# A change to a kernel

A Trainium2 kernel in Tile for eight cores. Each change is traced through the code before it is run; then its result is given, and at the end why.

## The inputs

From the reference program:

~~~python
D_MODEL = 1024
BATCH = 1
SEQ = 1024
DEPTH = 1
CHUNK = 64
EPS = 1e-6
GDN_HEADS = 8
GDN_DK = 64
GDN_DV = 64
CONV_K = 4
GDN_QK = GDN_HEADS * GDN_DK
GDN_V = GDN_HEADS * GDN_DV
GDN_CONV_W = 2 * GDN_QK + GDN_V
FOX_HEADS = 8
FOX_DH = 64
FOX_W = FOX_HEADS * FOX_DH
Q_BLOCK = 128
N_BRANCH = 2
SPLIT_SIZES = (GDN_CONV_W, GDN_V, GDN_HEADS, GDN_HEADS,
               FOX_W, FOX_W, FOX_W, FOX_W, FOX_HEADS,
               N_BRANCH * D_MODEL)
D_IN = sum(SPLIT_SIZES)
kernel_name = "hybrid_gdn_fox_gated_merge"
_drawn_inputs = setup_float32
def setup_float32(seed: int = 0) -> dict:
    key = jax.random.key(0)
    ks = jax.random.split(key, 20)
    f32 = jnp.float32
    nrm = lambda k, shape, scale: jax.random.normal(k, shape, f32) * scale
    gain = lambda k, shape: 1.0 + 0.02 * jax.random.normal(k, shape, f32)
    dt = jnp.exp(jax.random.uniform(ks[5], (DEPTH, GDN_HEADS), f32,
                                    math_log(0.001), math_log(0.1)))
    return {
        'x': jax.random.normal(ks[0], (BATCH, SEQ, D_MODEL), f32),
        'norm_w': gain(ks[1], (DEPTH, D_MODEL)),
        'w_in': nrm(ks[2], (DEPTH, D_MODEL, D_IN), D_MODEL ** -0.5),
        'gate_b': nrm(ks[3], (DEPTH, N_BRANCH * D_MODEL), 0.02),
        'conv_w': nrm(ks[4], (DEPTH, CONV_K, GDN_CONV_W), CONV_K ** -0.5),
        'a_log': jnp.log(jax.random.uniform(ks[6], (DEPTH, GDN_HEADS), f32, 1.0, 16.0)),
        'dt_bias': dt + jnp.log(-jnp.expm1(-dt)),
        'gdn_norm_w': gain(ks[7], (DEPTH, GDN_DV)),
        'f_bias': 2.0 + 0.1 * jax.random.normal(ks[8], (DEPTH, FOX_HEADS), f32),
        'fox_qn_w': gain(ks[9], (DEPTH, FOX_DH)),
        'fox_kn_w': gain(ks[10], (DEPTH, FOX_DH)),
        'fox_on_w': gain(ks[11], (DEPTH, FOX_DH)),
        'w_up_gdn': nrm(ks[12], (DEPTH, GDN_V, D_MODEL), GDN_V ** -0.5),
        'w_up_fox': nrm(ks[13], (DEPTH, FOX_W, D_MODEL), FOX_W ** -0.5),
        'w_out': nrm(ks[14], (DEPTH, D_MODEL, D_MODEL), D_MODEL ** -0.5),
        'final_norm_w': gain(ks[15], (D_MODEL,)),
    }
def setup_float32(seed=0):
    import zlib
    import numpy as np
    out = dict(_drawn_inputs(seed))
    spreads = {}
    factors = {'norm_w': 3.235,
     'gate_b': 8.0,
     'gdn_norm_w': 8.0,
     'f_bias': 3.153,
     'fox_qn_w': 8.0,
     'fox_kn_w': 8.0,
     'fox_on_w': 8.0,
     'final_norm_w': 2.86}
    for name, (base, spread) in spreads.items():
        noise = np.random.default_rng([zlib.crc32(name.encode()), seed]).standard_normal(out[name].shape)
        drawn = base * np.exp(spread * noise) if base else spread * noise
        out[name] = __import__('jax').numpy.asarray(drawn.astype(out[name].dtype))
    for name, factor in factors.items():
        out[name] = (out[name] * factor).astype(out[name].dtype)
    return out
def setup_inputs():
    return {k: jnp.asarray(v).astype(jnp.bfloat16) for k, v in setup_float32(0).items()}
~~~

## The kernel

This version passes the check below.

~~~python
import contextlib
import numpy as np
import concourse.bass as bass
from concourse.libnrt import get_dma_mask_from_physical
from concourse.replica_groups import PhysicalAddress, logical_to_physical_core_id
from concourse import mybir
F32 = mybir.dt.float32
F16 = mybir.dt.float16
BF = mybir.dt.bfloat16
ALU = mybir.AluOpType
ACT = mybir.ActivationFunctionType
AX = mybir.AxisListType
P = 128
NT = 8
S = 1024
D = 1024
EPS = 1e-6
LEVELS = [2, 4, 8, 16, 32, 64]
MLEVELS = [1, 2, 4, 8, 16]
EXPTANH = "exp_and_others"
LNEXP = "natural_log_exp_and_others"
ALL8 = [list(range(8))]
def input_shard_spec():
    c8 = ("core_a", "core_b", "hbm")
    return {"x": (None, c8, None), "a_log": (None, c8), "dt_bias": (None, c8), "f_bias": (None, c8)}
def _consts16():
    k = np.arange(P)[:, None]
    f = np.arange(P)[None, :]
    cols = {}
    parts = []
    def add(name, a):
        cols[name] = (sum(p.shape[1] for p in parts), a.shape[1])
        parts.append(a.astype(np.float32))
    for b in MLEVELS:
        add("m%d" % b, -1.0 * (((k // b) % 2 == 0) & (f // b == k // b + 1)))
    add("aq", np.where(k == 64, 64.0, np.where(k == 65, 1.0, 0.0)))
    add("ak", np.where(k == 96, 64.0, np.where(k == 97, 1.0, 0.0)))
    return cols, np.concatenate(parts, 1).astype(np.float16)
def kernel(tc, ins, outs):
    nc = tc.nc
    out = outs[0]
    c16cols, c16np = _consts16()
    identd = nc.inline_tensor(np.concatenate([np.eye(P), np.triu(np.ones((P, P)))], 1).astype(np.float16), name="identconst")
    c16d = nc.inline_tensor(c16np, name="c16const")
    w_in = ins["w_in"]
    V = nc.vector
    A = nc.scalar
    G = nc.gpsimd
    T = nc.tensor
    def dep(a, b, sync=False):
        cls = mybir.DependencyClass.Sync if sync else mybir.DependencyClass.NoSync
        tc.add_manual_dep(a.ins, b.ins.name, mybir.DependencyInfo(cls, mybir.DependencyReason.DATA), reason="order")
    with contextlib.ExitStack() as es:
        es.enter_context(nc.allow_non_contiguous_dma("strided weight slices"))
        es.enter_context(nc.allow_low_precision("fp16 operands"))
        cst = es.enter_context(tc.sbuf_pool(name="cst", bufs=1))
        big = es.enter_context(tc.sbuf_pool(name="big", bufs=1))
        wk = es.enter_context(tc.sbuf_pool(name="wk", bufs=2))
        psg = es.enter_context(tc.psum_pool(name="psg", bufs=4))
        psf = es.enter_context(tc.psum_pool(name="psf", bufs=3))
        psw = es.enter_context(tc.psum_pool(name="psw", bufs=1))
        cnt = [0]
        def pt(shape, dt=F32, f=False):
            cnt[0] += 1
            return (psf if f else psg).tile(shape, dt, tag="f" if f else "g", name="ps%d" % cnt[0])
        tags = {"oall": "wgB", "WK": "Y2", "RT": "Y4", "yTG": "Y8", "mg0": "Y16", "mg1": "craw", "ob": "ysq", "fsq": "trig",
                "zf": "wC", "of": "wA", "yTF": "rn", "fwh": "wB", "ho": "y2", "jk0": "QN", "jk1": "rn", "pT": "hT", "yF": "M1"}
        def sb(shape, dt, name, pool=big):
            return pool.tile(shape, dt, name=name, tag=tags.get(name, name))
        def tt(e, o, a, b, op=ALU.mult):
            return e.tensor_tensor(out=o, in0=a, in1=b, op=op)
        def silu2(o, x_, th):
            return V.scalar_tensor_tensor(out=o, in0=th, scalar=1.0, in1=x_, op0=ALU.add, op1=ALU.mult)
        pre0 = A.preload_act_table_set(LNEXP)
        xo = sb([P, D], BF, "xo")
        nc.sync.dma_start(out=xo[:], in_=ins["x"][0])
        ident_t = sb([P, 2 * P], F16, "ident", cst)
        nc.scalar.dma_start(out=ident_t[:], in_=identd[:, :])
        ident = ident_t[:, 0:P]
        tri16 = ident_t[:, P:2 * P]
        normw = sb([P, NT], BF, "normw", cst)
        nc.scalar.dma_start(out=normw[:], in_=ins["norm_w"][0].rearrange("(t p) -> p t", p=P))
        pid_sp = nc.sync.partition_id()
        pid_pl = nc.gpsimd.partition_id()
        wv = w_in[0].rearrange("(t p) c -> p t c", p=P)
        wA = sb([P, NT, 256], BF, "wA")
        wB = sb([P, NT, 128], BF, "wB")
        wC = sb([P, NT, 128], BF, "wC")
        wS = sb([P, NT, 3], BF, "wS")
        def wload(dst, c0, off, w=64, stride=64):
            return nc.sync.dma_start(out=dst[:, :, c0:c0 + w], in_=wv[:, :, bass.ds(pid_sp * stride + off, w)])
        for s in range(2):
            wload(wA, s * 64, 512 * s)
        for i, off in enumerate((2048, 2056, 4112)):
            wload(wS, i, off, 1, 1)
        cw = sb([P, 2, 4], BF, "cw", cst)
        V.memset(cw[:], 0.0)
        cvw = ins["conv_w"][0].rearrange("k c -> c k")
        for s, (lo, g) in enumerate(((0, 0), (64, 0), (0, 1))):
            nc.gpsimd.dma_start(out=cw[lo:lo + 64, g, :], in_=cvw[bass.ds(pid_pl * 64 + 512 * s, 64), :])
        V.memset(cw[64:128, 1, 3:4], 1.0)
        c16 = sb(list(c16np.shape), F16, "c16", cst)
        def c16a(n):
            o, w = c16cols[n]
            return c16[:, o:o + w]
        eps1 = sb([P, 1], F32, "eps1", cst)
        V.memset(eps1[:], EPS)
        epsv = sb([P, 1], F32, "epsv", cst)
        V.memset(epsv[0:64], 256 * EPS)
        V.memset(epsv[64:128], 4 * EPS)
        normf = sb([P, NT], F32, "normf", cst)
        V.tensor_copy(normf[:], normw[:])
        def ln_(o, a, scale=1.0, bias=None):
            return A.activation(out=o, in_=a, func=ACT.Ln, bias=eps1[:] if bias is None else bias, scale=scale)
        def ex_(o, a, scale=-0.5):
            return A.activation(out=o, in_=a, func=ACT.Exp, scale=scale)
        mhalf = sb([P, NT], F32, "mhalf", cst)
        V.memset(mhalf[:], -0.5)
        def rsq_(v, scale, eps):
            V.tensor_scalar(out=v, in0=v, scalar1=scale, scalar2=eps, op0=ALU.mult, op1=ALU.add)
            return G.tensor_tensor(out=v, in0=v, in1=mhalf[:, 0:v.shape[-1]], op=ALU.pow)
        wrm = sb([P, 512], F16, "wrm")
        G.memset(wrm[:], 0.0)
        so2 = sb([P, 2], F32, "so2")
        jk0 = sb([P, 512], BF, "jk0")
        jk1 = sb([P, 512], BF, "jk1")
        A.activation(out=jk0[:], in_=xo[:, 0:512], func=ACT.Square, accum_out=so2[:, 0:1])
        V.scalar_tensor_tensor(out=jk1[:], in0=xo[:, 512:1024], scalar=1.0, in1=xo[:, 512:1024], op0=ALU.mult, op1=ALU.mult, accum_out=so2[:, 1:2])
        so = sb([P, 1], F32, "so")
        tt(V, so[:], so2[:, 0:1], so2[:, 1:2], ALU.add)
        ln_(so[:], so[:], 1.0 / D)
        ex0 = ex_(so[:], so[:])
        dep(ex0, pre0)
        ho = sb([P, D], F16, "ho")
        hTo = [sb([P, 4, P], F16, "hTo%d" % i) for i in range(2)]
        hTt = sb([P, 2, NT, 4, P], F16, "hT")
        hT = [hTt[:, 0], hTt[:, 1]]
        for i in range(2):
            V.tensor_scalar(out=ho[:, i * 512:(i + 1) * 512], in0=xo[:, i * 512:(i + 1) * 512], scalar1=so[:], scalar2=None, op0=ALU.mult)
            p = pt([P, 4, P], F16)
            for k in range(4):
                tr_own = T.transpose(p[:, k], ho[:, (4 * i + k) * P:(4 * i + k + 1) * P], ident)
            own = tt(V, hTo[i][:], p[:], normf[:, 4 * i:4 * i + 4].unsqueeze(2).to_broadcast([P, 4, P]))
        with tc.collective(replica_groups=ALL8, shared_outs=[hTt[:]], sems=2) as cc:
            inc = [cc.remote_dma_broadcast_einops(hT[i], hTo[i][:], remote_sem=cc.sems[i], repeat="R p k f -> S p R k f") for i in range(2)]
            for i in range(2):
                cc.wait_inc(cc.sems[i], inc[i], acquire=[hT[i]])
        wgs = [sb([P, NT, 1024], BF, "wgA"), sb([P, NT, 1024], BF, "wgB")]
        wupF = sb([P, 4, D], BF, "wupF")
        wupG = sb([P, 4, D], BF, "wupG")
        wo = sb([P, NT, D], BF, "wo")
        fw = sb([P, D], BF, "fw")
        gbT = sb([P, P], BF, "gbT", cst)
        V.memset(gbT[:], 0.0)
        late = [nc.sync.dma_start(out=c16[:], in_=c16d[:, :])]
        for s in range(2):
            late.append(wload(wA, 128 + s * 64, 1024 + 512 * s))
        for s in range(2):
            late.append(wload(wB, s * 64, 2064 + 512 * s))
        for s in range(2):
            late.append(wload(wC, s * 64, 3088 + 512 * s))
        late.append(nc.sync.dma_start(out=gbT[0:16, :], in_=ins["gate_b"][0].rearrange("(m p) -> m p", p=P)))
        for h in range(2):
            for i in range(2):
                late.append(nc.sync.dma_start(out=wgs[h][:, 4 * i:4 * i + 4, :], in_=wv[:, 4 * i:4 * i + 4, 4120 + 1024 * h:5144 + 1024 * h]))
        for wt, nm in ((wupF, "w_up_fox"), (wupG, "w_up_gdn")):
            wsrc = ins[nm][0].rearrange("(r g q) d -> r q g d", g=4, q=16)
            for r in range(8):
                late.append(nc.sync.dma_start(out=wt[16 * r:16 * r + 16], in_=wsrc[r]))
            if nm == "w_up_fox":
                for i in range(2):
                    late.append(nc.sync.dma_start(out=wo[:, 4 * i:4 * i + 4], in_=ins["w_out"][0].rearrange("(t p) d -> p t d", p=P)[:, 4 * i:4 * i + 4]))
        late.append(nc.sync.dma_start(out=fw[:], in_=ins["final_norm_w"][:].partition_broadcast(P)))
        dep(late[0], own, sync=True)
        for a, b in zip(late[1:], late[:-1]):
            dep(a, b)
        with tc.issue_after(own.ins):
            ones32 = sb([P, P], F32, "ones32", cst)
            V.memset(ones32[:], 1.0)
            id64 = sb([64, 64], F32, "id64", cst)
            V.tensor_copy(id64[:], ident[0:64, 0:64])
            tri32 = sb([P, P], F32, "tri32", cst)
            V.tensor_copy(tri32[:], tri16)
            sm32 = sb([P, P], F32, "sm32", cst)
            V.tensor_scalar(out=sm32[:], in0=tri16, scalar1=-1.0, scalar2=1.0, op0=ALU.mult, op1=ALU.add)
            cwf = sb([P, 2, 4], F32, "cwf", cst)
            V.tensor_copy(cwf[:], cw[:])
            dg = sb([P, 2, 4, P], F16, "dg")
            for g in range(2):
                for k in range(4):
                    V.tensor_scalar(out=dg[:, g, k], in0=ident, scalar1=cwf[:, g, k:k + 1], scalar2=None, op0=ALU.mult)
            blkb = sb([P, P], BF, "blkb", cst)
            blkm = sb([P, P], BF, "blkm", cst)
            for bt, v0, v1 in ((blkb, 64.0, 1.0), (blkm, 1.0 / 64, 1.0 / 64)):
                V.memset(bt[:], 0.0)
                V.memset(bt[0:64, 0:64], v0)
                V.memset(bt[64:128, 64:128], v1)
            craw = sb([P, 2, 4 + S], F16, "craw")
            V.memset(craw[:, :, 0:4], 0.0)
            KN = sb([P, S], F16, "KN")
            V.memset(KN[:], 0.0)
            Ys = []
            for b in LEVELS:
                yb = sb([P, NT, P], F16, "Y%d" % b)
                V.memset(yb[:], 0.0)
                V.tensor_copy(yb[:].rearrange("p t (n two b) -> p t n two b", two=2, b=b)[:, :, :, 1, :],
                              ident.rearrange("p (n two b) -> p n two b", two=2, b=b)[:, :, 1, :].unsqueeze(1).to_broadcast([P, NT, P // (2 * b), b]))
                Ys.append(yb)
            Ms = {}
            for b in MLEVELS:
                Ms[b] = sb([P, NT, P], F16, "M%d" % b)
            kt = sb([P, NT, P], F16, "kt")
            mt = sb([P, NT, P], F16, "mt")
            V.memset(kt[:], 0.0)
            V.memset(mt[:], 0.0)
            vaug = sb([P, NT, 65], F16, "vaug")
            V.memset(vaug[:, :, 64:65], 1.0)
            mx = sb([P, NT, 2], F32, "mx")
            V.memset(mx[:, 0:4, 1:2], -3e38)
            identb = sb([P, P], BF, "identb", cst)
            V.tensor_copy(identb[:], ident)
            ident2 = sb([P, P], BF, "ident2", cst)
            V.tensor_scalar(out=ident2[:], in0=ident, scalar1=2.0, scalar2=None, op0=ALU.mult)
            dti = sb([P, P], F16, "dti", cst)
            tt(V, dti[:], ident, tri16, ALU.subtract)
            mneg_qk = sb([P, P], BF, "mneg_qk", cst)
            V.tensor_scalar(out=mneg_qk[:], in0=dti[:], scalar1=1e30, scalar2=None, op0=ALU.mult)
            mneg_kq = sb([P, P], BF, "mneg_kq", cst)
            V.tensor_scalar(out=mneg_kq[:], in0=tri16, scalar1=1e30, scalar2=-1e30, op0=ALU.mult, op1=ALU.add)
        hp = sb([P, 3], BF, "hp", cst)
        for i, nm in enumerate(("a_log", "dt_bias", "f_bias")):
            nc.scalar.dma_start(out=hp[:, i:i + 1], in_=ins[nm][0].partition_broadcast(P))
        nqk = sb([64, 2], BF, "nqk", cst)
        nc.scalar.dma_start(out=nqk[:, 0:1], in_=ins["fox_qn_w"][0].rearrange("(p o) -> p o", o=1))
        nc.scalar.dma_start(out=nqk[:, 1:2], in_=ins["fox_kn_w"][0].rearrange("(p o) -> p o", o=1))
        nw = sb([P, 2, 64], BF, "nw", cst)
        for i, nm in enumerate(("gdn_norm_w", "fox_on_w")):
            nc.scalar.dma_start(out=nw[:, i, :], in_=ins[nm][0].partition_broadcast(P))
        hpf = sb([P, 3], F32, "hpf", cst)
        V.tensor_copy(hpf[:], hp[:])
        nea = sb([P, 1], F32, "nea", cst)
        A.activation(out=nea[:], in_=hpf[:, 0:1], func=ACT.Exp)
        V.tensor_scalar(out=nea[:], in0=nea[:], scalar1=-1.0, scalar2=None, op0=ALU.mult)
        wqk = sb([P, 1], F32, "wqk", cst)
        V.memset(wqk[:], 1.0)
        V.scalar_tensor_tensor(out=wqk[0:64], in0=nqk[:, 0:1], scalar=0.125, in1=nqk[:, 1:2], op0=ALU.mult, op1=ALU.mult)
        pj = {}
        def proj(nm, w, c0, half):
            for h in range(2):
                if half == 0:
                    pj[nm, h] = pt([P, 4, P], f=(nm != "G1"))
                for kk in range(4):
                    T.matmul(pj[nm, h][:], lhsT=w[:, half * 4 + kk, c0:c0 + P], rhs=hT[half][:, 4 * h:4 * h + 4, kk, :],
                             start=(half == 0 and kk == 0), stop=(half == 1 and kk == 3))
        def evac(nm, g, h, e):
            dst = craw[:, g, 4 + h * 512:4 + (h + 1) * 512]
            src = pj[nm, h][:].rearrange("p a b -> p (a b)")
            return A.copy(dst, src) if e is A else V.tensor_copy(dst, src)
        y2 = sb([P, 2, S], F16, "y2")
        ysq = sb([P, S], BF, "ysq")
        QN = sb([P, S], F16, "QN")
        rn = sb([P, S], F16, "rn")
        def conv(g, h):
            p = pt([P, 512], f=(g == 1))
            for k in range(4):
                T.matmul(p[:], lhsT=dg[:, g, k], rhs=craw[:, g, 1 + k + h * 512:1 + k + h * 512 + 512], start=(k == 0), stop=(k == 3))
            th = wk.tile([P, 512], F32, name="th", tag="w32")
            ta = A.activation(out=th[:], in_=p[:], func=ACT.Tanh, scale=0.5)
            sl = slice(h * 512, (h + 1) * 512)
            silu2(y2[:, g, sl], p[:], th[:])
            if g == 0:
                tt(V, ysq[:, sl], y2[:, 0, sl], y2[:, 0, sl])
            return ta
        pwarm = psw.tile([P, 512], F32, tag="w", name="pwarm")
        for i in range(14):
            dep(T.matmul(pwarm[:], lhsT=ident, rhs=wrm[:], start=True, stop=True), tr_own)
        pbaf = pt([P, NT, 3], f=True)
        proj("G1", wA, 0, 0)
        for t in range(NT):
            for k in range(NT):
                T.matmul(pbaf[:, t], lhsT=hT[k // 4][:, t, k % 4, :], rhs=wS[:, k, :], start=(k == 0), stop=(k == NT - 1))
        proj("G1", wA, 0, 1)
        evac("G1", 0, 0, A)
        evac("G1", 0, 1, V)
        lns = []
        va = sb([P, 3, NT], F32, "va")
        V.tensor_scalar(out=va[:, 0], in0=pbaf[:, :, 0], scalar1=-1.0, scalar2=None, op0=ALU.mult)
        V.tensor_scalar(out=va[:, 1], in0=pbaf[:, :, 1], scalar1=hpf[:, 1:2], scalar2=None, op0=ALU.add)
        V.tensor_scalar(out=va[:, 2], in0=pbaf[:, :, 2], scalar1=hpf[:, 2:3], scalar2=-1.0, op0=ALU.add, op1=ALU.mult)
        e1 = sb([P, 3, NT], F32, "e1")
        V.scalar_tensor_tensor(out=e1[:], in0=va[:], scalar=-1.0, in1=va[:], op0=ALU.mult, op1=ALU.min)
        ex_(e1[:], e1[:], 1.0)
        ln1 = sb([P, 3, NT], F32, "ln1")
        ln0 = ln_(ln1[:], e1[:], bias=1.0)
        dep(ln0, ex0)
        pre_t = A.preload_act_table_set(EXPTANH)
        dep(pre_t, ln0)
        sp = sb([P, 3, NT], F32, "sp")
        V.scalar_tensor_tensor(out=sp[:], in0=va[:], scalar=0.0, in1=ln1[:], op0=ALU.max, op1=ALU.add)
        g8 = sb([P, NT], F32, "g8")
        V.tensor_scalar(out=g8[:], in0=sp[:, 1], scalar1=nea[:], scalar2=None, op0=ALU.mult)
        gsp = sb([P, 2, NT], F16, "gsp")
        V.tensor_scalar(out=gsp[:, 0], in0=g8[:], scalar1=-30000.0, scalar2=None, op0=ALU.max)
        V.scalar_tensor_tensor(out=gsp[:, 1], in0=g8[:], scalar=-30000.0, in1=gsp[:, 0], op0=ALU.max, op1=ALU.subtract)
        lb = sb([P, 2, NT], F32, "lb")
        V.tensor_scalar(out=lb[:, 0], in0=sp[:, 0], scalar1=-1.0, scalar2=None, op0=ALU.mult)
        V.tensor_scalar(out=lb[:, 1], in0=sp[:, 2], scalar1=-1.0, scalar2=None, op0=ALU.mult)
        pg = pt([P, 3, NT], f=True)
        T.matmul(pg[:, 0], lhsT=tri32[:], rhs=g8[:], start=True, stop=True)
        T.matmul(pg[:, 1], lhsT=sm32[:], rhs=g8[:], start=True, stop=True)
        T.matmul(pg[:, 2], lhsT=ones32[:], rhs=g8[:], start=True, stop=True)
        ebias = sb([P, NT], F32, "ebias")
        tt(V, ebias[:], lb[:, 0], pg[:, 0], ALU.subtract)
        tanh1 = [conv(0, h) for h in range(2)]
        pre1 = A.preload_act_table_set(LNEXP)
        for t_ in tanh1:
            dep(t_, pre_t)
            dep(pre1, t_)
        for h in range(2):
            sl = slice(h * 512, (h + 1) * 512)
            p = pt([P, 512])
            T.matmul(p[:], lhsT=blkb[:], rhs=ysq[:, sl], start=True, stop=True)
            rl = wk.tile([P, 512], F32, name="rl", tag="w32")
            lns.append(ln_(rl[:], p[:], bias=epsv[:]))
            ex_(rn[:, sl], rl[:])
            tt(V, KN[0:64, sl], y2[64:128, 0, sl], rn[64:128, sl])
            tt(V, QN[:, sl], y2[:, 0, sl], rn[:, sl])
        EB = sb([P, NT, P], F16, "EB")
        AT = sb([P, NT, P], F16, "AT")
        N = sb([P, NT, P], F16, "N")
        X = sb([P, NT, P], F16, "X")
        U = sb([P, NT, P], F16, "U")
        halves = [slice(0, 4), slice(4, 8)]
        pes = [pt([P, 4, P]) for _ in range(2)]
        pks = [pt([P, 4, P]) for _ in range(2)]
        for h in range(2):
            for t in range(4):
                for i in range(2):
                    T.matmul(pes[h][:, t], lhsT=gsp[:, i, 4 * h + t:4 * h + t + 1].to_broadcast([P, P]), rhs=tri16, start=(i == 0), stop=False)
                T.matmul(pes[h][:, t], lhsT=identb[:], rhs=mneg_kq[:], start=False, stop=True)
            for t in range(4):
                A.activation(out=EB[:, 4 * h + t], in_=pes[h][:, t], func=ACT.Exp, bias=ebias[:, 4 * h + t:4 * h + t + 1])
        for h in range(2):
            for t in range(4):
                ts = slice((4 * h + t) * P, (4 * h + t + 1) * P)
                T.matmul(pks[h][:, t], lhsT=KN[:, ts], rhs=KN[:, ts], start=True, stop=True)
            sl = halves[h]
            tt(V, N[:, sl], pks[h][:], EB[:, sl])
            tt(V, Ms[1][:, sl], N[:, sl], c16a("m1").unsqueeze(1).to_broadcast([P, 4, P]))
            tt(V, U[:, sl], Ms[1][:, sl], ident.unsqueeze(1).to_broadcast([P, 4, P]), ALU.add)
            tt(V, Ms[2][:, sl], N[:, sl], c16a("m2").unsqueeze(1).to_broadcast([P, 4, P]))
        for h in range(2):
            p = pt([P, 4, P], F16)
            for t in range(4):
                x0 = T.transpose(p[:, t], U[:, 4 * h + t], ident)
            A.copy(X[:, halves[h]], p[:])
        for b in (4, 8, 16):
            for h in range(2):
                sl = slice(4 * h, 4 * h + 4)
                tt(V if b == 4 else G, Ms[b][:, sl], N[:, sl], c16a("m%d" % b).unsqueeze(1).to_broadcast([P, 4, P]))
        beta = sb([P, NT], F32, "beta")
        ex_(beta[:], sp[:, 0], -1.0)
        eg = sb([P, 3, NT], F32, "eg")
        ex_(eg[:], pg[:], 1.0)
        eneg = sb([P, NT], F32, "eneg")
        V.tensor_scalar(out=eneg[:], in0=eg[:, 0], scalar1=-1.0, scalar2=None, op0=ALU.mult)
        tt(V, eg[:, 1], eg[:, 1], beta[:])
        VK = sb([P, NT, P], F16, "VK")
        qg = sb([P, NT, 64], F16, "qg")
        ktl = sb([P, NT, 64], F16, "ktl")
        zg = sb([P, NT, 64], F32, "zg")
        tanh2 = []
        glI = sb([64, NT, 64], F32, "glI")
        def bc(a, n=NT):
            return a.unsqueeze(2).to_broadcast([P, n, 64])
        def fill_qk():
            p = pt([P, NT, P], F16, f=True)
            for t in range(NT):
                T.transpose(p[:, t], QN[:, t * P:(t + 1) * P], ident)
            tt(V, qg[:], p[:, :, 0:64], bc(eg[:, 0]))
            tt(V, VK[:, :, 64:128], p[:, :, 64:128], bc(eneg[:]))
            tt(V, ktl[:], p[:, :, 64:128], bc(eg[:, 1]))
        def fill_at(h):
            sl = slice(4 * h, 4 * h + 4)
            p = pt([P, 4, P], f=True)
            for t in range(4):
                ts = slice((4 * h + t) * P, (4 * h + t + 1) * P)
                T.matmul(p[:, t], lhsT=KN[:, ts], rhs=QN[:, ts], start=True, stop=True)
            tt(V, AT[:, sl], p[:], EB[:, sl])
            if h:
                tt(G, glI[:], id64[:].unsqueeze(1).to_broadcast([64, NT, 64]), eg[0:64, 2].unsqueeze(2).to_broadcast([64, NT, 64]))
        def fill_conv():
            tanh2.extend(conv(1, h) for h in range(2))
        def fill_vz():
            p = pt([P, NT, P], F16, f=True)
            for t in range(NT):
                T.transpose(p[:, t], y2[:, 1, t * P:(t + 1) * P], ident)
            A.mul(VK[:, :, 0:64], p[:, :, 0:64], 0.5)
            V.scalar_tensor_tensor(out=zg[:], in0=p[:, :, 64:128], scalar=0.5, in1=nw[:, 0:1].to_broadcast([P, NT, 64]), op0=ALU.mult, op1=ALU.mult)
        proj("G2", wA, 128, 0)
        proj("G2", wA, 128, 1)
        for h in range(2):
            evac("G2", 1, h, V if h else A)
        proj("F1", wB, 0, 0)
        proj("F1", wB, 0, 1)
        QP = sb([P, S], F16, "QP")
        KB = sb([P, S], F16, "KB")
        ptok = sb([P, NT, P], F32, "ptok")
        pres = {}
        def hilo(dst, src, c0):
            V.tensor_scalar(out=dst[:, :, c0], in0=src, scalar1=-1.0 / 64, scalar2=None, op0=ALU.mult)
            r = wk.tile([P, NT], F32, name="hl")
            V.scalar_tensor_tensor(out=r[:], in0=dst[:, :, c0], scalar=-64.0, in1=src, op0=ALU.mult, op1=ALU.subtract)
            V.tensor_copy(dst[:, :, c0 + 1], r[:])
        def fox_prep():
            for h in range(2):
                sl = slice(h * 512, (h + 1) * 512)
                src = pj["F1", h][:].rearrange("p a b -> p (a b)")
                fsq_ = wk.tile([P, 512], BF, name="fxsq", tag="wbf")
                A.activation(out=fsq_[:], in_=src, func=ACT.Square)
                p = pt([P, 512], f=True)
                T.matmul(p[:], lhsT=blkm[:], rhs=fsq_[:], start=True, stop=True)
                rf = wk.tile([P, 512], F32, name="rf", tag="w32f")
                lns.append(ln_(rf[:], p[:]))
                ex_(rf[:], rf[:])
                V.scalar_tensor_tensor(out=QP[:, sl], in0=src, scalar=wqk[:], in1=rf[:], op0=ALU.mult, op1=ALU.mult)
                G.tensor_copy(KB[0:64, sl], QP[64:128, sl])
            pre_d = pres["d"] = A.preload_act_table_set(EXPTANH)
            for l_ in lns:
                dep(l_, pre1)
                dep(pre_d, l_)
        def fox_aug():
            oq = c16cols["aq"][0]
            ok = c16cols["ak"][0]
            G.tensor_copy(QP[64:128, :], c16[64:128, oq:oq + 1].to_broadcast([64, S]))
            G.tensor_copy(KB[96:128, :], c16[96:128, ok:ok + 1].to_broadcast([32, S]))
            lf = lb[:, 1]
            pc = pt([P, NT], f=True)
            T.matmul(pc[:], lhsT=tri32[:], rhs=lf, start=True, stop=False)
            for d in range(1, NT):
                T.matmul(pc[:, d:NT], lhsT=ones32[:], rhs=lf[:, 0:NT - d], start=False, stop=(d == NT - 1))
            hilo(kt, pc[:], 64)
            p = pt([P, NT, P], F16, f=True)
            for t in range(NT):
                T.transpose(p[:, t], kt[:, t], ident)
            A.copy(KB[64:96, :], p[64:96].rearrange("p a b -> p (a b)"))
        def fox_tok():
            for tp in range(2):
                p = pt([P, 4, P], f=True)
                for t in range(4):
                    for k in range(NT):
                        T.matmul(p[:, t], lhsT=hT[k // 4][:, 4 * tp + t, k % 4, :], rhs=wC[:, k, :], start=(k == 0), stop=(k == NT - 1))
                A.copy(ptok[:, 4 * tp:4 * tp + 4], p[:])
            G.tensor_copy(vaug[:, :, 0:64], ptok[:, :, 0:64])
        pT = sb([P, NT, S], F16, "pT")
        of = sb([P, NT, 65], F32, "of")
        exps = []
        def pass1(i):
            for c in range(0, (i + 1) * P, 512):
                w = min(512, (i + 1) * P - c)
                last = c + w == (i + 1) * P
                p = pt([P, 512], f=True)
                T.matmul(p[:, 0:w], lhsT=QP[:, i * P:(i + 1) * P], rhs=KB[:, c:c + w], start=True, stop=not last)
                if last:
                    T.matmul(p[:, w - P:w], lhsT=identb[:], rhs=mneg_qk[:], start=False, stop=True)
                V.reduce_max(out=mx[:, i, c // 512:c // 512 + 1], in_=p[:, 0:w], axis=AX.X)
        def maxrows():
            m8 = sb([P, NT], F32, "m8")
            V.reduce_max(out=m8[:], in_=mx[:], axis=AX.X)
            hilo(mt, m8[:], 96)
            p = pt([P, NT, P], F16, f=True)
            for t in range(NT):
                T.transpose(p[:, t], mt[:, t], ident)
            A.copy(QP[96:128, :], p[96:128].rearrange("p a b -> p (a b)"))
        def pass2(j):
            for c in range(j * P, S, 512):
                w = min(512, S - c)
                first = c == j * P
                p = pt([P, 512], f=True)
                T.matmul(p[:, 0:w], lhsT=KB[:, j * P:(j + 1) * P], rhs=QP[:, c:c + w], start=True, stop=not first)
                if first:
                    T.matmul(p[:, 0:P], lhsT=identb[:], rhs=mneg_kq[:], start=False, stop=True)
                exps.append(ex_(pT[:, j, c:c + w], p[:, 0:w], 1.0))
        def pv(jg):
            p = pt([P, 4, 65], f=True)
            for i in range(4 * jg, 4 * jg + 4):
                for j in range(i + 1):
                    T.matmul(p[:, i - 4 * jg], lhsT=pT[:, j, i * P:(i + 1) * P], rhs=vaug[:, j], start=(j == 0), stop=(j == i))
            A.copy(of[:, 4 * jg:4 * jg + 4], p[:])
        steps = [lambda i=i: pass1(i) for i in range(NT)] + [maxrows]
        steps += [lambda j=j: pass2(j) for j in range(4)] + [lambda: pv(0)]
        steps += [lambda j=j: pass2(j) for j in range(4, 8)] + [lambda: pv(1)]
        steps.reverse()
        def fox(n=1):
            for _ in range(n):
                if steps:
                    steps.pop()()
        fills = {2: (fox_prep, fox_aug), 4: (fill_qk, fill_conv), 8: (fill_vz, fox_tok), 16: (lambda: fill_at(0), lambda: fill_at(1))}
        for li, b in enumerate(LEVELS):
            Y = Ys[li]
            nb_ = P // (2 * b)
            def part(ap, odd):
                return ap.rearrange("p (n two b) -> p n two b", two=2, b=b)[:, :, odd, :]
            def part4(ap, odd):
                return ap.rearrange("p t (n two b) -> p t n two b", two=2, b=b)[:, :, :, odd, :]
            py = [pt([P, 4, nb_, b]) for _ in range(2)]
            for h in range(2):
                for t in range(4):
                    T.matmul(py[h][:, t], lhsT=(Ms[b] if b < 32 else N)[:, 4 * h + t], rhs=part(X[:, 4 * h + t], 0), start=True, stop=True)
                if b < 32:
                    A.copy(part4(Y[:, halves[h]], 0), py[h][:])
                else:
                    for o in range(nb_):
                        rows = slice((2 * o + 1) * b, (2 * o + 2) * b)
                        A.mul(Y[rows, halves[h], 2 * o * b:(2 * o + 1) * b], py[h][rows, :, o, :], -1.0)
            for h in range(2):
                sl = halves[h]
                if b != 64:
                    p2 = pt([P, 4, nb_, b])
                    for t in range(4):
                        n = 4 * h + t
                        T.matmul(p2[:, t], lhsT=U[:, n], rhs=part(Y[:, n], 0), start=True, stop=True)
                    xe = part4(X[:, sl], 0)
                    tt(V, xe, p2[:], xe, ALU.add)
                p = pt([P, 4, nb_, b])
                for t in range(4):
                    n = 4 * h + t
                    T.matmul(p[:, t], lhsT=Y[:, n], rhs=part(U[:, n], 1), start=True, stop=True)
                A.copy(part4(U[:, sl], 1), p[:])
            for f_ in fills.get(b, ()):
                f_()
            fox(0 if b == 2 else 3)
        WK = sb([P, NT, P], F16, "WK")
        RT = sb([64, NT, P], F16, "RT")
        PTm = sb([64, NT, 64], F16, "PTm")
        for h in range(2):
            sl = slice(4 * h, 4 * h + 4)
            p = pt([P, 4, P])
            for t in range(4):
                n = 4 * h + t
                T.matmul(p[:, t], lhsT=U[:, n], rhs=VK[:, n], start=True, stop=True)
            A.copy(WK[:, sl], p[:])
            p = pt([64, 4, 64])
            for t in range(4):
                n = 4 * h + t
                T.matmul(p[:, t], lhsT=WK[:, n, 64:128], rhs=ktl[:, n], start=True, stop=True)
            tt(V, PTm[:, sl], p[:], glI[:, sl], ALU.add)
            p = pt([64, 4, P])
            for t in range(4):
                n = 4 * h + t
                T.matmul(p[:, t], lhsT=qg[:, n], rhs=ident, start=True, stop=False)
                T.matmul(p[:, t], lhsT=WK[:, n, 64:128], rhs=AT[:, n], start=False, stop=True)
            A.copy(RT[:, sl], p[:])
            fox(2)
        St = sb([64, NT, 64], F16, "St")
        yG = sb([P, NT, 64], F16, "yG")
        lnG = []
        ogs = []
        for h in range(2):
            for n in range(4 * h, 4 * h + 4):
                if n < NT - 1:
                    p = pt([64, 64])
                    T.matmul(p[:], lhsT=ktl[:, n], rhs=WK[:, n, 0:64], start=True, stop=(n == 0))
                    if n > 0:
                        T.matmul(p[:], lhsT=PTm[:, n], rhs=St[:, n], start=False, stop=True)
                    V.tensor_copy(St[:, n + 1], p[:])
                fox()
            og = pt([P, 4, 64])
            for n in range(4 * h, 4 * h + 4):
                T.matmul(og[:, n - 4 * h], lhsT=AT[:, n], rhs=WK[:, n, 0:64], start=True, stop=(n == 0))
                if n > 0:
                    T.matmul(og[:, n - 4 * h], lhsT=RT[:, n], rhs=St[:, n], start=False, stop=True)
            sl = slice(4 * h, 4 * h + 4)
            gsq = wk.tile([P, 4, 64], F32, name="gsq", tag="wgs")
            A.activation(out=gsq[:], in_=og[:], func=ACT.Square)
            tt(V, zg[:, sl], zg[:, sl], og[:])
            gs = wk.tile([P, 4], F32, name="gs")
            V.tensor_reduce(out=gs[:], in_=gsq[:], axis=AX.X, op=ALU.add)
            rsq_(gs[:], 1.0 / 64, EPS)
            tt(V, yG[:, sl], zg[:, sl], bc(gs[:], 4))
        def pack_y(ysrc, nm):
            yT = sb([64, NT, P], F16, "yT" + nm)
            p_ = pt([64, NT, P], F16, f=(nm == "F"))
            for t in range(NT):
                T.transpose(p_[:, t], ysrc[:, t], ident)
            V.tensor_copy(yT[:, 0:4], p_[:, 0:4])
            A.copy(yT[:, 4:8], p_[:, 4:8])
            return yT
        yTG = pack_y(yG, "G")
        fox(99)
        zf = sb([P, NT, 64], F32, "zf")
        gts = [A.activation(out=zf[:], in_=ptok[:, :, 64:128], func=ACT.Tanh, scale=0.5)] + tanh2
        gt = sb([P, 16, P], F32, "gt")
        for mh in (2, 3, 0, 1):
            p = psw.tile([P, 4, P], F32, tag="w", name="pgate%d" % mh)
            for mm in range(4):
                m = 4 * mh + mm
                dep(T.matmul(p[:, mm], lhsT=gbT[:], rhs=ident[:, m:m + 1].to_broadcast([P, P]), start=True, stop=False), x0)
                for k in range(NT):
                    T.matmul(p[:, mm], lhsT=wgs[m // 8][:, k, (m % 8) * P:(m % 8 + 1) * P], rhs=hTo[k // 4][:, k % 4], start=False, stop=(k == NT - 1))
            gts.append(A.activation(out=gt[:, 4 * mh:4 * mh + 4], in_=p[:], func=ACT.Tanh, scale=0.5))
        for t_ in gts:
            dep(t_, pres["d"])
        silu2(zf[:], ptok[:, :, 64:128], zf[:])
        V.scalar_tensor_tensor(out=zf[:], in0=zf[:], scalar=0.5, in1=nw[:, 1:2].to_broadcast([P, NT, 64]), op0=ALU.mult, op1=ALU.mult)
        tt(V, zf[:], zf[:], of[:, :, 0:64])
        fsq = sb([P, NT, 64], F32, "fsq")
        A.activation(out=fsq[:], in_=of[:, :, 0:64], func=ACT.Square)
        fs = sb([P, NT], F32, "fs")
        V.tensor_reduce(out=fs[:], in_=fsq[:], axis=AX.X, op=ALU.add)
        fl = sb([P, NT], F32, "fl")
        V.scalar_tensor_tensor(out=fl[:], in0=of[:, :, 64], scalar=EPS, in1=of[:, :, 64], op0=ALU.mult, op1=ALU.mult)
        V.scalar_tensor_tensor(out=fs[:], in0=fs[:], scalar=1.0 / 64, in1=fl[:], op0=ALU.mult, op1=ALU.add)
        G.tensor_tensor(out=fs[:], in0=fs[:], in1=mhalf[:], op=ALU.pow)
        yF = sb([P, NT, 64], F16, "yF")
        tt(V, yF[:], zf[:], bc(fs[:]))
        yTF = pack_y(yF, "F")
        oall = sb([P, 2, NT, 512], BF, "oall")
        for e in range(2):
            G.memset(oall[:, e], 0.0)
        yrG = sb([P, 4, P], F16, "yrG")
        yrF = sb([P, 4, P], F16, "yrF")
        with tc.collective(replica_groups=ALL8, shared_outs=[yrG[:], yrF[:]], sems=2) as cc:
            inc = [cc.remote_dma_broadcast_einops(yr[:], yT[:], remote_sem=sem, rearrange="R (g q) S f -> S (R q) g f", sizes={"g": 4, "q": 16})
                   for yr, yT, sem in ((yrG, yTG, cc.sems[0]), (yrF, yTF, cc.sems[1]))]
            cc.wait_inc(cc.sems[0], inc[0], acquire=[yrG[:]])
            cc.wait_inc(cc.sems[1], inc[1], acquire=[yrF[:]])
        acc = [pt([P, 512], f=True) for _ in range(2)]
        for e in range(2):
            T.matmul(acc[e][:], lhsT=ident2[:], rhs=xo[:, e * 512:(e + 1) * 512], start=True, stop=False)
        mgs = {}
        for br, wt, yr in ((0, wupG, yrG), (1, wupF, yrF)):
            mg = mgs[br] = sb([P, NT, P], F16, "mg%d" % br)
            for mh in range(2):
                sl = slice(4 * mh, 4 * mh + 4)
                p = pt([P, 4, P])
                for m in range(4 * mh, 4 * mh + 4):
                    for g in range(4):
                        T.matmul(p[:, m - 4 * mh], lhsT=wt[:, g, m * P:(m + 1) * P], rhs=yr[:, g], start=(g == 0), stop=(g == 3))
                silu2(mg[:, sl], p[:], gt[:, br * 8 + 4 * mh:br * 8 + 4 * mh + 4])
                if br == 1:
                    tt(V, mg[:, sl], mg[:, sl], mgs[0][:, sl], ALU.add)
                    for m in range(4 * mh, 4 * mh + 4):
                        for e in range(2):
                            T.matmul(acc[e][:], lhsT=mg[:, m], rhs=wo[:, m, e * 512:(e + 1) * 512], start=False, stop=(m == NT - 1))
        rs2 = sb([P, 2], F32, "rs2")
        for e in range(2):
            jk = wk.tile([P, 512], BF, name="jk", tag="wbf")
            A.activation(out=jk[:], in_=acc[e][:], func=ACT.Square, accum_out=rs2[:, e:e + 1])
        rr = sb([P, 1], F32, "rr")
        tt(V, rr[:], rs2[:, 0:1], rs2[:, 1:2], ALU.add)
        rsq_(rr[:], 1.0 / D, 4 * EPS)
        ob = sb([P, 2, 512], BF, "ob")
        with tc.collective(replica_groups=ALL8, shared_outs=[oall[:]], sems=2) as cc:
            for e in range(2):
                V.scalar_tensor_tensor(out=ob[:, e], in0=acc[e][:], scalar=rr[:], in1=fw[:, e * 512:(e + 1) * 512], op0=ALU.mult, op1=ALU.mult)
            for arm in tc.SwitchCoreId([mybir.EngineType.Pool]):
                r = arm.logical % 8
                base = arm.logical - r
                phys = [logical_to_physical_core_id(base + i, arm.node_id_4) for i in range(8)]
                masks = [get_dma_mask_from_physical(phys[i], phys[0]) for i in range(8)]
                root = PhysicalAddress.from_phys(phys[0], node_id=arm.node_id_4)
                if r:
                    for e in range(2):
                        cc.remote_dma(oall[:, e, r], ob[:, e], remote_sem=cc.sems[e], pid=root.pnc, routing_id=root.rid, dma_engine_mask=masks[r])
                else:
                    cc.wait_entry_barrier(synchronizes=[oall[:]])
                    for e in range(2):
                        cc.wait_inc(cc.sems[e], sum(bin(m).count("1") for m in masks[1:]), acquire=[oall[:, e]])
        ov = out[0].rearrange("(r p) (e f) -> p e r f", p=P, e=2)
        for e in range(2):
            nc.scalar.dma_start(out=ov[:, e, 0], in_=ob[:, e])
        for e in range(2):
            nc.sync.dma_start(out=ov[:, e, 1:4], in_=oall[:, e, 1:4])
            nc.scalar.dma_start(out=ov[:, e, 4:8], in_=oall[:, e, 4:8])
~~~

## The check

Each version is built for the chip and then run in the instruction-level simulator with its race detector on. The run must end, and the outputs must be finite and agree with the reference within bounds. A version can fail by a data race, a semaphore race, a deadlock, NaN or inf, wrong values, a read of memory that it has not written, or a refusal by the build. The simulator fills memory that was never written with NaN and refuses most reads of bytes that still belong to an earlier tile. Tile gives a tile its slot at its first write; tiles of one tag take their slots in the order in which the code first writes them, while other ready work may be reordered; a deadlock over slots is found when the kernel is built.

## Change 1, to the kernel above

~~~diff
--- before.py
+++ after.py
@@ -63,8 +63,8 @@
         def pt(shape, dt=F32, f=False):
             cnt[0] += 1
             return (psf if f else psg).tile(shape, dt, tag="f" if f else "g", name="ps%d" % cnt[0])
-        tags = {"oall": "wgB", "WK": "Y2", "RT": "Y4", "yTG": "Y8", "mg0": "Y16", "mg1": "craw", "ob": "ysq", "fsq": "trig",
-                "zf": "wC", "of": "wA", "yTF": "rn", "fwh": "wB", "ho": "y2", "jk0": "QN", "jk1": "rn", "pT": "hT", "yF": "M1"}
+        tags = {"oall": "wgB", "WK": "Y2", "RT": "Y4", "yTG": "Y8", "mg0": "Y16", "mg1": "craw", "ob": "ysq", "af": "EB",
+                "zf": "wC", "yTF": "rn", "fwh": "wB", "ho": "y2", "jk0": "QN", "jk1": "rn", "pT": "hT", "yF": "M1"}
         def sb(shape, dt, name, pool=big):
             return pool.tile(shape, dt, name=name, tag=tags.get(name, name))
         def tt(e, o, a, b, op=ALU.mult):
@@ -105,6 +105,8 @@
             return c16[:, o:o + w]
         eps1 = sb([P, 1], F32, "eps1", cst)
         V.memset(eps1[:], EPS)
+        eps4 = sb([P, 1], F32, "eps4", cst)
+        V.memset(eps4[:], 4 * EPS)
         epsv = sb([P, 1], F32, "epsv", cst)
         V.memset(epsv[0:64], 256 * EPS)
         V.memset(epsv[64:128], 4 * EPS)
@@ -453,7 +455,6 @@
                 A.copy(ptok[:, 4 * tp:4 * tp + 4], p[:])
             G.tensor_copy(vaug[:, :, 0:64], ptok[:, :, 0:64])
         pT = sb([P, NT, S], F16, "pT")
-        of = sb([P, NT, 65], F32, "of")
         exps = []
         def pass1(i):
             for c in range(0, (i + 1) * P, 512):
@@ -481,15 +482,37 @@
                 if first:
                     T.matmul(p[:, 0:P], lhsT=identb[:], rhs=mneg_kq[:], start=False, stop=True)
                 exps.append(ex_(pT[:, j, c:c + w], p[:, 0:w], 1.0))
-        def pv(jg):
-            p = pt([P, 4, 65], f=True)
-            for i in range(4 * jg, 4 * jg + 4):
+        zf = sb([P, NT, 64], F32, "zf")
+        yF = sb([P, NT, 64], F16, "yF")
+        fl = sb([P, NT], F32, "fl")
+        def fox_gate():
+            zth = A.activation(out=zf[:], in_=ptok[:, :, 64:128], func=ACT.Tanh, scale=0.5)
+            dep(zth, pres["d"])
+            silu2(zf[:], ptok[:, :, 64:128], zf[:])
+            V.scalar_tensor_tensor(out=zf[:], in0=zf[:], scalar=0.5, in1=nw[:, 1:2].to_broadcast([P, NT, 64]), op0=ALU.mult, op1=ALU.mult)
+            return zth
+        def pv(lo, n):
+            sl = slice(lo, lo + n)
+            p = pt([P, n, 65], f=True)
+            for i in range(lo, lo + n):
                 for j in range(i + 1):
-                    T.matmul(p[:, i - 4 * jg], lhsT=pT[:, j, i * P:(i + 1) * P], rhs=vaug[:, j], start=(j == 0), stop=(j == i))
-            A.copy(of[:, 4 * jg:4 * jg + 4], p[:])
+                    T.matmul(p[:, i - lo], lhsT=pT[:, j, i * P:(i + 1) * P], rhs=vaug[:, j], start=(j == 0), stop=(j == i))
+            fsq = wk.tile([P, n, 64], F32, name="fsq%d" % n, tag="wgs")
+            A.activation(out=fsq[:], in_=p[:, :, 0:64], func=ACT.Square)
+            V.tensor_copy(fl[:, sl], p[:, :, 64])
+            tt(V, zf[:, sl], zf[:, sl], p[:, :, 0:64])
+            V.scalar_tensor_tensor(out=fl[:, sl], in0=fl[:, sl], scalar=EPS, in1=fl[:, sl], op0=ALU.mult, op1=ALU.mult)
+            fs = wk.tile([P, n], F32, name="fs%d" % n)
+            V.tensor_reduce(out=fs[:], in_=fsq[:], axis=AX.X, op=ALU.add)
+            V.scalar_tensor_tensor(out=fs[:], in0=fs[:], scalar=1.0 / 64, in1=fl[:, sl], op0=ALU.mult, op1=ALU.add)
+            lns2.append(A.activation(out=fs[:], in_=fs[:], func=ACT.Ln))
+            ex_(fs[:], fs[:])
+            tt(V, yF[:, sl], zf[:, sl], bc(fs[:], n))
+        lns2 = []
         steps = [lambda i=i: pass1(i) for i in range(NT)] + [maxrows]
-        steps += [lambda j=j: pass2(j) for j in range(4)] + [lambda: pv(0)]
-        steps += [lambda j=j: pass2(j) for j in range(4, 8)] + [lambda: pv(1)]
+        steps += [lambda j=j: pass2(j) for j in range(4)] + [lambda: pv(0, 4)]
+        steps += [lambda j=j: pass2(j) for j in range(4, 6)] + [lambda: pv(4, 2)]
+        steps += [lambda j=j: pass2(j) for j in range(6, 8)] + [lambda: pv(6, 2)]
         steps.reverse()
         def fox(n=1):
             for _ in range(n):
@@ -530,6 +553,22 @@
             for f_ in fills.get(b, ()):
                 f_()
             fox(0 if b == 2 else 3)
+        zth = fox_gate()
+        gt = sb([P, 16, P], F32, "gt")
+        def gate(mh, p):
+            for mm in range(4):
+                m = 4 * mh + mm
+                dep(T.matmul(p[:, mm], lhsT=gbT[:], rhs=ident[:, m:m + 1].to_broadcast([P, P]), start=True, stop=False), x0)
+                for k in range(NT):
+                    T.matmul(p[:, mm], lhsT=wgs[m // 8][:, k, (m % 8) * P:(m % 8 + 1) * P], rhs=hTo[k // 4][:, k % 4], start=False, stop=(k == NT - 1))
+            return A.activation(out=gt[:, 4 * mh:4 * mh + 4], in_=p[:], func=ACT.Tanh, scale=0.5)
+        tanh2.append(zth)
+        for mh in (2, 3):
+            tanh2.append(gate(mh, psw.tile([P, 4, P], F32, tag="w", name="pgate%d" % mh)))
+        pre_n = A.preload_act_table_set(LNEXP)
+        for t_ in tanh2:
+            dep(t_, pres["d"])
+            dep(pre_n, t_)
         WK = sb([P, NT, P], F16, "WK")
         RT = sb([64, NT, P], F16, "RT")
         PTm = sb([64, NT, 64], F16, "PTm")
@@ -554,67 +593,56 @@
             fox(2)
         St = sb([64, NT, 64], F16, "St")
         yG = sb([P, NT, 64], F16, "yG")
-        lnG = []
-        ogs = []
-        for h in range(2):
-            for n in range(4 * h, 4 * h + 4):
-                if n < NT - 1:
-                    p = pt([64, 64])
-                    T.matmul(p[:], lhsT=ktl[:, n], rhs=WK[:, n, 0:64], start=True, stop=(n == 0))
-                    if n > 0:
-                        T.matmul(p[:], lhsT=PTm[:, n], rhs=St[:, n], start=False, stop=True)
-                    V.tensor_copy(St[:, n + 1], p[:])
-                fox()
-            og = pt([P, 4, 64])
-            for n in range(4 * h, 4 * h + 4):
-                T.matmul(og[:, n - 4 * h], lhsT=AT[:, n], rhs=WK[:, n, 0:64], start=True, stop=(n == 0))
+        fo = 0
+        og = None
+        for n in range(NT):
+            if n < NT - 1:
+                p = pt([64, 64])
+                T.matmul(p[:], lhsT=ktl[:, n], rhs=WK[:, n, 0:64], start=True, stop=(n == 0))
                 if n > 0:
-                    T.matmul(og[:, n - 4 * h], lhsT=RT[:, n], rhs=St[:, n], start=False, stop=True)
-            sl = slice(4 * h, 4 * h + 4)
-            gsq = wk.tile([P, 4, 64], F32, name="gsq", tag="wgs")
-            A.activation(out=gsq[:], in_=og[:], func=ACT.Square)
-            tt(V, zg[:, sl], zg[:, sl], og[:])
-            gs = wk.tile([P, 4], F32, name="gs")
-            V.tensor_reduce(out=gs[:], in_=gsq[:], axis=AX.X, op=ALU.add)
-            rsq_(gs[:], 1.0 / 64, EPS)
-            tt(V, yG[:, sl], zg[:, sl], bc(gs[:], 4))
+                    T.matmul(p[:], lhsT=PTm[:, n], rhs=St[:, n], start=False, stop=True)
+                V.tensor_copy(St[:, n + 1], p[:])
+            lo, w = (0, 4) if n < 4 else (n - n % 2, 2)
+            if n == lo:
+                og = pt([P, w, 64])
+            T.matmul(og[:, n - lo], lhsT=AT[:, n], rhs=WK[:, n, 0:64], start=True, stop=(n == 0))
+            if n > 0:
+                T.matmul(og[:, n - lo], lhsT=RT[:, n], rhs=St[:, n], start=False, stop=True)
+            fox()
+            if n == lo + w - 1:
+                sl = slice(lo, lo + w)
+                gsq = wk.tile([P, w, 64], F32, name="gsq%d" % w, tag="wgs")
+                A.activation(out=gsq[:], in_=og[:], func=ACT.Square)
+                tt(V, zg[:, sl], zg[:, sl], og[:])
+                gs = wk.tile([P, w], F32, name="gs%d" % w)
+                V.tensor_reduce(out=gs[:], in_=gsq[:], axis=AX.X, op=ALU.add)
+                lns2.append(ln_(gs[:], gs[:], 1.0 / 64))
+                ex_(gs[:], gs[:])
+                tt(V, yG[:, sl], zg[:, sl], bc(gs[:], w))
         def pack_y(ysrc, nm):
             yT = sb([64, NT, P], F16, "yT" + nm)
-            p_ = pt([64, NT, P], F16, f=(nm == "F"))
-            for t in range(NT):
-                T.transpose(p_[:, t], ysrc[:, t], ident)
-            V.tensor_copy(yT[:, 0:4], p_[:, 0:4])
-            A.copy(yT[:, 4:8], p_[:, 4:8])
+            for lo, w in ((0, 6), (6, 2)):
+                p_ = pt([64, w, P], F16, f=(nm == "F"))
+                for t in range(w):
+                    T.transpose(p_[:, t], ysrc[:, lo + t], ident)
+                if w == 6 and nm == "G":
+                    A.copy(yT[:, lo:lo + w], p_[:])
+                else:
+                    V.tensor_copy(yT[:, lo:lo + w], p_[:])
             return yT
         yTG = pack_y(yG, "G")
         fox(99)
-        zf = sb([P, NT, 64], F32, "zf")
-        gts = [A.activation(out=zf[:], in_=ptok[:, :, 64:128], func=ACT.Tanh, scale=0.5)] + tanh2
-        gt = sb([P, 16, P], F32, "gt")
-        for mh in (2, 3, 0, 1):
-            p = psw.tile([P, 4, P], F32, tag="w", name="pgate%d" % mh)
-            for mm in range(4):
-                m = 4 * mh + mm
-                dep(T.matmul(p[:, mm], lhsT=gbT[:], rhs=ident[:, m:m + 1].to_broadcast([P, P]), start=True, stop=False), x0)
-                for k in range(NT):
-                    T.matmul(p[:, mm], lhsT=wgs[m // 8][:, k, (m % 8) * P:(m % 8 + 1) * P], rhs=hTo[k // 4][:, k % 4], start=False, stop=(k == NT - 1))
-            gts.append(A.activation(out=gt[:, 4 * mh:4 * mh + 4], in_=p[:], func=ACT.Tanh, scale=0.5))
-        for t_ in gts:
-            dep(t_, pres["d"])
-        silu2(zf[:], ptok[:, :, 64:128], zf[:])
-        V.scalar_tensor_tensor(out=zf[:], in0=zf[:], scalar=0.5, in1=nw[:, 1:2].to_broadcast([P, NT, 64]), op0=ALU.mult, op1=ALU.mult)
-        tt(V, zf[:], zf[:], of[:, :, 0:64])
-        fsq = sb([P, NT, 64], F32, "fsq")
-        A.activation(out=fsq[:], in_=of[:, :, 0:64], func=ACT.Square)
-        fs = sb([P, NT], F32, "fs")
-        V.tensor_reduce(out=fs[:], in_=fsq[:], axis=AX.X, op=ALU.add)
-        fl = sb([P, NT], F32, "fl")
-        V.scalar_tensor_tensor(out=fl[:], in0=of[:, :, 64], scalar=EPS, in1=of[:, :, 64], op0=ALU.mult, op1=ALU.mult)
-        V.scalar_tensor_tensor(out=fs[:], in0=fs[:], scalar=1.0 / 64, in1=fl[:], op0=ALU.mult, op1=ALU.add)
-        G.tensor_tensor(out=fs[:], in0=fs[:], in1=mhalf[:], op=ALU.pow)
-        yF = sb([P, NT, 64], F16, "yF")
-        tt(V, yF[:], zf[:], bc(fs[:]))
         yTF = pack_y(yF, "F")
+        for l_ in lns2:
+            dep(l_, pre_n)
+        pre_g = A.preload_act_table_set(EXPTANH)
+        pre_e = A.preload_act_table_set(LNEXP)
+        for l_ in lns2:
+            dep(pre_g, l_)
+        for mh in (0, 1):
+            t_ = gate(mh, psw.tile([P, 4, P], F32, tag="w", name="pgate%d" % mh) if mh == 0 else pt([P, 4, P]))
+            dep(t_, pre_g)
+            dep(pre_e, t_)
         oall = sb([P, 2, NT, 512], BF, "oall")
         for e in range(2):
             G.memset(oall[:, e], 0.0)
@@ -640,20 +668,22 @@
                 silu2(mg[:, sl], p[:], gt[:, br * 8 + 4 * mh:br * 8 + 4 * mh + 4])
                 if br == 1:
                     tt(V, mg[:, sl], mg[:, sl], mgs[0][:, sl], ALU.add)
-                    for m in range(4 * mh, 4 * mh + 4):
-                        for e in range(2):
+                    for m, e in [(m, e) for m in range(4) for e in range(2)] if mh == 0 else [(m, e) for e in range(2) for m in range(4, 8)]:
                             T.matmul(acc[e][:], lhsT=mg[:, m], rhs=wo[:, m, e * 512:(e + 1) * 512], start=False, stop=(m == NT - 1))
         rs2 = sb([P, 2], F32, "rs2")
+        af = sb([P, 2, 512], BF, "af")
         for e in range(2):
             jk = wk.tile([P, 512], BF, name="jk", tag="wbf")
             A.activation(out=jk[:], in_=acc[e][:], func=ACT.Square, accum_out=rs2[:, e:e + 1])
+            tt(V, af[:, e], acc[e][:], fw[:, e * 512:(e + 1) * 512])
         rr = sb([P, 1], F32, "rr")
         tt(V, rr[:], rs2[:, 0:1], rs2[:, 1:2], ALU.add)
-        rsq_(rr[:], 1.0 / D, 4 * EPS)
+        dep(ln_(rr[:], rr[:], 1.0 / D, eps4[:]), pre_e)
+        ex_(rr[:], rr[:])
         ob = sb([P, 2, 512], BF, "ob")
         with tc.collective(replica_groups=ALL8, shared_outs=[oall[:]], sems=2) as cc:
             for e in range(2):
-                V.scalar_tensor_tensor(out=ob[:, e], in0=acc[e][:], scalar=rr[:], in1=fw[:, e * 512:(e + 1) * 512], op0=ALU.mult, op1=ALU.mult)
+                V.tensor_scalar(out=ob[:, e], in0=af[:, e], scalar1=rr[:], scalar2=None, op0=ALU.mult)
             for arm in tc.SwitchCoreId([mybir.EngineType.Pool]):
                 r = arm.logical % 8
                 base = arm.logical - r
~~~

### Trace

1. The diff, hunk by hunk.
 - `tags`: `of` and `fsq` are dropped, and `af` goes on tag `EB`.
 - `eps4`, [P,1] fp32 in `cst`, is set by a memset.
 - `of` is removed.
 - `zf` (tag `wC`), `yF` (tag `M1`) and `fl` move ahead of the steps. `fox_gate` is new, and `pv(lo, n)` now finishes the FoX norm itself with Ln and Exp. `lns2` is new, and `steps` is split 4/2/2.
 - After the level loop come `fox_gate()`, `gate`, the gates 2 and 3 on `psw`, and `pre_n` with its edges.
 - The state loop is merged, with `og` widths 4, 2, 2 and Ln/Exp in place of `pow`.
 - `pack_y` is split 6+2. `lns2` gets edges to `pre_n`, `pre_g` and `pre_e`, and gates 0 and 1 follow, one on `psw` and one on `psg`.
 - The tail reorders the last `acc` matmuls, adds `af`, and uses Ln/Exp for `rr`.

2. `af` on tag `EB`: `EB` is [P,8,128] fp16, 2048 bytes per partition, and `af` is [P,2,512] bf16, also 2048 bytes. The last reader of `EB` is `tt(V, AT[:, sl], p[:], EB[:, sl])` in `fill_at`, traced at level 16. `af` is first written after the merge, so this reuse is ordered.

3. `eps4` is written by `V.memset(eps4[:], 4 * EPS)` before `ln_(rr[:], rr[:], 1.0 / D, eps4[:])` uses it as a per-partition bias. The Trainium skill allows a [128,1] pointer bias on ScalarE. The `af` product takes one PSUM input, `acc[e]`, and one SBUF input, `fw`, which the skill's limit of one PSUM tensor input per VectorE instruction permits.

4. Who writes `zf` before `pv` reads it? The step list is `pass1` 0..7 (indices 0 to 7), `maxrows` (8), `pass2` 0..3 (9 to 12), `pv(0, 4)` (13), `pass2` 4 and 5 (14, 15), `pv(4, 2)` (16), `pass2` 6 and 7 (17, 18), `pv(6, 2)` (19). `steps.reverse()` followed by `pop()` plays them in that order.

5. The calls inside the loop are `fox(0 if b == 2 else 3)`. Level 2 runs none. Level 4 runs indices 0 to 2, level 8 runs 3 to 5, level 16 runs 6 to 8, level 32 runs 9 to 11, and level 64 runs 12 to 14. Thus `pv(0, 4)`, index 13, is traced inside the loop at b = 64, and `zth = fox_gate()` is traced only after the loop.

6. `pv(0, 4)` executes `tt(V, zf[:, sl], zf[:, sl], p[:, :, 0:64])` with `sl` 0:4. The writers of `zf` are the tanh, `silu2` and the product in `fox_gate`, all later, and this `tt` itself. So the first write of `zf` is an instruction that also reads it. Its slot last held `wC`, the bf16 weights read by `fox_tok`. The operand therefore has no data under the name `zf`. This would be a read fault if the run started.

7. Does the scheduler reach a run? The edges around that call need a walk. `dep(a, b)` makes a follow b, as `dep(ex0, pre0)` shows: the Exp follows its table preload.
 - `lns2.append(A.activation(out=fs[:], in_=fs[:], func=ACT.Ln))` puts the Ln of `pv(0, 4)` in `lns2`.
 - `for l_ in lns2: dep(l_, pre_n)` makes that Ln follow `pre_n`.
 - `tanh2.append(zth)` with `dep(pre_n, t_)` makes `pre_n` follow `zth`.
 - `zth` writes all of `zf`, in `A.activation(out=zf[:], ...)`.

8. What must `zth` follow? In `pv(0, 4)` the last line is `tt(V, yF[:, sl], zf[:, sl], bc(fs[:], n))`, traced earlier, and it reads `zf[:, 0:4]`. The write of `zf` by `zth` must follow that read, a write-after-read edge Tile records from access history. The read needs `fs` from `ex_(fs[:], fs[:])`, which needs the Ln on `fs`. The Ln follows `pre_n`, and `pre_n` follows `zth`. The circle is `zth` → `yF` product → Exp → Ln → `pre_n` → `zth`.

9. Could the circle be opened by reordering? All these edges are either data edges or manual edges between fixed instructions. No slot choice or priority removes one, and NoSync on ScalarE still fixes the order of Ln, preload and tanh. The scheduler runs out of ready instructions with this group left, so the circle is certain on every schedule.

10. The other `pv` calls: the `WK` loop's two `fox(2)` calls play indices 15 to 18 after `fox_gate`, and index 19 comes in the state loop. Their Ln instructions are traced after `pre_n`, and the calls read a written `zf`. Only the first call is out of place.

11. The state loop: `St[:, n + 1]` is written at trip n, and `og` at trip n reads `St[:, n]`, written at trip n-1. Trip 0 uses no state, and trip 7 writes none. The groups are 0..3, 4..5 and 6..7, with `og[:, n - lo]` within width. `psg` has four slots and at most `og` plus a transient `p` are live. This holds.

12. Gates: `gate` for mh 2 and 3 uses `psw` in turn, and mh 0 the same slot after its tanh. mh 1 takes a `psg` tile of one bank. In the tail, mh 0 accumulates m 0..3 and mh 1 then m 4..7 per e, with stop at m = 7. `pack_y` covers t 0..5 and 6..7 of `yT`. All indices fit.

13. Weighing. Two faults arise from one misplacement: the unwritten `zf` operand of `pv(0, 4)`, and the dependency circle through `pre_n`. The circle is met while the kernel is scheduled, before any simulated read, and does not depend on timing. The read would be met only in a run. The forecast is a deadlock found at the build, with the read of an earlier tile's bytes as the runner-up.

Verdict before the run: it deadlocks (chance of passing: 3 in 100).

### Result

The version deadlocked.

~~~text
concourse.bass_interp.DeadlockException: Deadlock detected!
Core 0, ins I-1088, InstActivation from kernel.py::508 deadlocked waiting for instruction I-1175, InstLoadActFuncSet from kernel.py::568 to start in instruction I-1088
Core 0, ins I-1089, InstActivation from kernel.py::118 deadlocked waiting for instruction I-1088, InstActivation from kernel.py::508 to complete in instruction I-1089
Core 0, ins I-1090, InstTensorTensor from kernel.py::71 deadlocked waiting for instruction I-1089, InstActivation from kernel.py::118 to complete in instruction I-1090
Core 0, ins I-1095, InstActivation from kernel.py::489 deadlocked waiting for instruction I-1090, InstTensorTensor from kernel.py::71 to complete in instruction I-1095
Core 0, ins I-1096, InstTensorScalarPtr from kernel.py::73 deadlocked waiting for instruction I-1090, InstTensorTensor from kernel.py::71 to complete in instruction I-1096
Core 0, ins I-1096, InstTensorScalarPtr from kernel.py::73 deadlocked waiting for instruction I-1095, InstActivation from kernel.py::489 to complete in instruction I-1096
Core 0, ins I-1097, InstTensorScalarPtr from kernel.py::492 deadlocked waiting for instruction I-1096, InstTensorScalarPtr from kernel.py::73 to complete in instruction I-1097
Core 0, ins I-1175, InstLoadActFuncSet from kernel.py::568 deadlocked waiting for instruction I-1095, InstActivation from kernel.py::489 to start in instruction I-1175
Core 0, ins I-1220, InstTensorTensor from kernel.py::71 deadlocked waiting for instruction I-1097, InstTensorScalarPtr from kernel.py::492 to complete in instruction I-1220
Core 0, ins I-1225, InstActivation from concourse/ke
~~~

## Trying a fix

Step 8 found this circle: I-1088 is the Ln at 508, I-1089 the Exp at 118, I-1090 the `yF` product at 71, I-1095 the tanh at 489, I-1175 `pre_n` at 568. The repair must trace `fox_gate` before `pv(0, 4)` and after `fox_tok`; the level-32 fills do.

~~~diff
--- before.py
+++ after.py
@@ -519,5 +519,6 @@
                 if steps:
                     steps.pop()()
-        fills = {2: (fox_prep, fox_aug), 4: (fill_qk, fill_conv), 8: (fill_vz, fox_tok), 16: (lambda: fill_at(0), lambda: fill_at(1))}
+        fills = {2: (fox_prep, fox_aug), 4: (fill_qk, fill_conv), 8: (fill_vz, fox_tok), 16: (lambda: fill_at(0), lambda: fill_at(1)),
+                 32: (lambda: tanh2.append(fox_gate()),)}
         for li, b in enumerate(LEVELS):
             Y = Ys[li]
@@ -554,5 +555,4 @@
                 f_()
             fox(0 if b == 2 else 3)
-        zth = fox_gate()
         gt = sb([P, 16, P], F32, "gt")
         def gate(mh, p):
@@ -563,5 +563,4 @@
                     T.matmul(p[:, mm], lhsT=wgs[m // 8][:, k, (m % 8) * P:(m % 8 + 1) * P], rhs=hTo[k // 4][:, k % 4], start=False, stop=(k == NT - 1))
             return A.activation(out=gt[:, 4 * mh:4 * mh + 4], in_=p[:], func=ACT.Tanh, scale=0.5)
-        tanh2.append(zth)
         for mh in (2, 3):
             tanh2.append(gate(mh, psw.tile([P, 4, P], F32, tag="w", name="pgate%d" % mh)))
~~~

The level-32 fills run after `ptok` is written and two levels before index 13, so `zf` is written before `pv(0, 4)` reads it. The tanh then needs nothing from that call, and `pre_n` still follows it through `tanh2`. The Ln still waits for a preload traced later, but gates 2 and 3 need no tile that it holds. The remaining risk is a fault in the new tail or in slot use that the deadlock hid; none appears in the printed lines. Chance of passing: 86 in 100.

The patched version passed the check.

The run confirms that the circle is gone and that nothing it hid fails the check; the patched version was not run on a chip. The patch cures the fault and keeps every part of the change, moving only `fox_gate` forward. The forecast's "two levels before index 13" is false: level 32 is one level before 64, where that index is played. Moving `pre_n` ahead of level 64's `fox(3)` was not needed.

## Why change 1 failed

`dep(a, b)` makes a follow b, as the code's uses and the message show, and Tile orders a write behind the reads of the same bytes of a tile traced before it. An edge may name an instruction traced later, but closes a circle if that one already waits for the reader. In the starting kernel `pv` only copied to `of`, used no Ln, and `zf` was formed after `fox(99)`, so no such reader came before its writer.

On a chip. The build stops while the instructions are being ordered, so no program exists and nothing reaches a chip.

The trace in hindsight. Steps 5, 7 and 8 decided it, and they hold: the counts of played steps, the direction of the manual edges and the write-after-read edge are those of the code and the message.

One side remark in step 1 is false: `lns2` has edges only to `pre_n` and `pre_g`. The edges of `pre_e` come from gates 0 and 1, through `dep(pre_e, t_)`, and from the last Ln, which follows it. The forecast does not rest on this.

Step 9's answer, that no reordering opens the circle, agrees with the result. Step 6's second fault, `zf` read before it is written, was not run to. The patched version does not have it, since `fox_gate` is traced at level 32 and index 13 comes at level 64.

To carry over. When work is moved into a queue of deferred steps, count which step each call plays and check that every buffer a step reads is written earlier in the code; a late writer waits behind that reader, and a manual edge that makes the reader wait on the writer closes a circle.
